# A change to a kernel

A Trainium2 kernel in Tile. Each change is traced through the code before it is run; then its result is given, and at the end why.

## The inputs

From the reference program:

~~~python
D_MODEL = 1024
BATCH = 1
SEQ = 2048
DEPTH = 1
GRID_W = 64
CTX_LEN = 256
MLA_HEADS = 8
MLA_Q_RANK = 256
MLA_KV_RANK = 256
MLA_NOPE = 64
MLA_ROPE = 32
MLA_V = 64
MLA_SCALE = (MLA_NOPE + MLA_ROPE) ** -0.5
Q_BLOCK = 128
RET_HEADS = 4
RET_DK = 128
RET_DV = 128
RET_CHUNK = 128
D_FF = 2816
CONV_WIDTH = 3
ROPE_BASE = 10000.0
EPS = 1e-6
MLA_WIDTH = MLA_HEADS * MLA_V
RET_WIDTH = RET_HEADS * RET_DV
MIX_WIDTH = MLA_WIDTH + RET_WIDTH
IN_SIZES = (MLA_Q_RANK, MLA_KV_RANK, MLA_ROPE, RET_HEADS * RET_DK, RET_HEADS * RET_DK, RET_WIDTH, RET_WIDTH)
IN_SPLITS = tuple(int(v) for v in np.cumsum(IN_SIZES)[:-1])
IN_COLS = int(sum(IN_SIZES))
kernel_name = 'hybrid_mla_retention_dit_block'
_drawn_inputs = setup_inputs
def setup_inputs(seed: int = 0) -> dict:
    key = jax.random.key(seed)
    ks = jax.random.split(key, 21)
    nrm = lambda k, shape, scale: jax.random.normal(k, shape, jnp.float32) * scale
    h = jnp.arange(RET_HEADS, dtype=jnp.float32)
    decay_init = jnp.log(-jnp.log(1.0 - 2.0 ** (-5.0 - h)))
    return {
        'x': nrm(ks[0], (BATCH, SEQ, D_MODEL), 1.0),
        'c': nrm(ks[1], (BATCH, D_MODEL), 1.0),
        'ctx': nrm(ks[2], (BATCH, CTX_LEN, D_MODEL), 1.0),
        'c_ctx': nrm(ks[3], (D_MODEL,), 1.0),
        'w_ada': nrm(ks[4], (DEPTH, D_MODEL, 6 * D_MODEL), 0.5 * D_MODEL ** -0.5),
        'b_ada': nrm(ks[5], (DEPTH, 6 * D_MODEL), 0.02),
        'g_norm1': 1.0 + nrm(ks[6], (DEPTH, D_MODEL), 0.02),
        'w_in': nrm(ks[7], (DEPTH, D_MODEL, IN_COLS), D_MODEL ** -0.5),
        'g_q': 1.0 + nrm(ks[8], (DEPTH, MLA_Q_RANK), 0.02),
        'w_uq': nrm(ks[9], (DEPTH, MLA_Q_RANK, MLA_HEADS * (MLA_NOPE + MLA_ROPE)), MLA_Q_RANK ** -0.5),
        'g_kv': 1.0 + nrm(ks[10], (DEPTH, MLA_KV_RANK), 0.02),
        'w_ukv': nrm(ks[11], (DEPTH, MLA_KV_RANK, MLA_HEADS * (MLA_NOPE + MLA_V)), MLA_KV_RANK ** -0.5),
        'ret_decay': decay_init[None, None, :] + nrm(ks[12], (DEPTH, 2, RET_HEADS), 0.05),
        'g_ret': 1.0 + nrm(ks[13], (DEPTH, RET_WIDTH), 0.02),
        'w_out': nrm(ks[14], (DEPTH, MIX_WIDTH, D_MODEL), MIX_WIDTH ** -0.5),
        'g_norm2': 1.0 + nrm(ks[15], (DEPTH, D_MODEL), 0.02),
        'w_up': nrm(ks[16], (DEPTH, D_MODEL, 2 * D_FF), D_MODEL ** -0.5),
        'conv_w': nrm(ks[17], (DEPTH, CONV_WIDTH, 2 * D_FF), CONV_WIDTH ** -0.5),
        'conv_b': nrm(ks[18], (DEPTH, 2 * D_FF), 0.02),
        'w_down': nrm(ks[19], (DEPTH, D_FF, D_MODEL), D_FF ** -0.5),
        'g_final': 1.0 + nrm(ks[20], (D_MODEL,), 0.02),
    }
def setup_inputs(seed=0):
    import zlib
    import numpy as np
    out = dict(_drawn_inputs(seed))
    spreads = {}
    factors = {'ctx': 3.08,
     'c_ctx': 2.945,
     'g_norm1': 8.0,
     'g_q': 8.0,
     'w_uq': 3.984,
     'g_kv': 8.0,
     'g_ret': 8.0,
     'g_norm2': 8.0,
     'conv_b': 8.0,
     'g_final': 2.947}
    for name, (base, spread) in spreads.items():
        noise = np.random.default_rng([zlib.crc32(name.encode()), seed]).standard_normal(out[name].shape)
        drawn = base * np.exp(spread * noise) if base else spread * noise
        out[name] = __import__('jax').numpy.asarray(drawn.astype(out[name].dtype))
    for name, factor in factors.items():
        out[name] = (out[name] * factor).astype(out[name].dtype)
    return out
~~~

## The kernel

This version passes the check below. Parts that the changes do not touch are left out, as marked.

~~~python
from contextlib import ExitStack
import numpy as np
import concourse.bass as bass
import concourse.tile as tile
from concourse import mybir
from concourse._compat import with_exitstack
F32 = mybir.dt.float32
F32R = mybir.dt.float32r
BF16 = mybir.dt.bfloat16
AF = mybir.ActivationFunctionType
ALU = mybir.AluOpType
AX = mybir.AxisListType
PSUM = bass.MemoryType.PSUM
DRAM = bass.MemoryType.DRAM
P = 128
S = 2048
L = 256
D = 1024
KT = D // P
NT = S // P
NC = L // P
NK = S + L
NKT = NK // P
H = 8
RH = 4
FF = 2816
NF = FF // P
# ... lines 28 to 32 left out
def hybrid_block(ctx: ExitStack, tc: tile.TileContext, x, xT, c, cx, c_ctx, w_ada1, b_ada1, w_ada2, b_ada2, g_norm1,
                 w_mla, w_ret, g_q, w_uq, g_kv, w_ukv, ret_decay, g_ret, w_out, g_norm2, w_up,
# ... lines 35 to 37 left out
    def tpool(**kw):
        if kw.get("space") is not DRAM:
            kw["reuse_waits"] = "tile"
        return tc.tile_pool(**kw)
    const = ctx.enter_context(tpool(name="const", bufs=1))
    small = ctx.enter_context(tpool(name="small", bufs=3))
    dram = ctx.enter_context(tpool(name="dram", bufs=1, space=DRAM))
    def f32(ap):
        return ap.bitcast(F32)
    def dma(o, i):
        nc.sync.dma_start(out=f32(o) if o.dtype == F32R else o, in_=f32(i) if i.dtype == F32R else i)
    def store(o, i):
        act.dma_start(out=f32(o) if o.dtype == F32R else o, in_=f32(i) if i.dtype == F32R else i)
# ... lines 51 to 74 left out
    hT_d = [dt_([P, KT, P], f"hT_d{i}") if i < NT else dt_([P, 2, KT, P], f"hT_d{i}", F32R) for i in range(NT + NC)]
    BLK = [(i * 512, min(512, NK - i * 512)) for i in range(5)]
    qn_d = [[dt_([512, 512], f"qn_d{a}_{b}", F32R) for b in range(4)] for a in range(2)]
    qp_d = [[dt_([256, 512], f"qp_d{a}_{b}", F32R) for b in range(4)] for a in range(2)]
    kn_d = [[dt_([512, n], f"kn_d{a}_{b}", F32R) for b, (_, n) in enumerate(BLK)] for a in range(2)]
    kp_d = [dt_([P, n], f"kp_d{b}", F32R) for b, (_, n) in enumerate(BLK)]
    v_d = [dt_([H, P, n // P, P], f"v_d{b}", F32R) for b, (_, n) in enumerate(BLK)]
    mod_d = dt_([4, D], "mod_d")
    qb_d = [dt_([P, RH, P], f"qb_d{i}") for i in range(NT)]
    kvb_d = [dt_([P, RH, P], f"kvb_d{i}") for i in range(NT)]
    y_d = [dt_([P, 2, RH * P], f"y_d{i}") for i in range(NT)]
    sb0_d = dt_([P, RH, P], "sb0_d")
    ri_d = dt_([H, NT, P], "ri_d")
    oT_d = [dt_([P, S], f"oT_d{t}") for t in range(4)]
    oR_d = dt_([4, P, S], "oR_d")
    xn_d = [dt_([P, D], f"xn_d{i}") for i in range(NT)]
    CHK = [(0, 640, 0), (640, 640, 638), (1280, 768, 1276)]
    CNX = 768
    WSET = (("A1", "A2"), ("S3", "G2"), ("S1", "S4"), ("S2",))
    upw_d = [[dt_([P, len(ks), 2, 512], f"upw_d{f}_{n}", F32R) for n, ks in enumerate(WSET)] for f in range(NF)]
    wo_d = [dt_([P, 2, 2, 512], f"wo_d{t}", F32R) for t in range(KT)]
    dwn_d = [dt_([P, 2, 2, 512], f"dwn_d{f}", F32R) for f in range(NF)]
    h2_d, t_d = [[dt_([P, KT, n + 4], f"{k}_d{c_}") for c_, (_, n, _) in enumerate(CHK)] for k in ("h2", "t")]
    cvp = ctx.enter_context(tpool(name="cvp", bufs=1))
# ... lines 99 to 102 left out
    wmm = wmx.enter_context(tpool(name="wm", bufs=1))
    with ExitStack() as rf:
        wr = {}
        wr[0] = [wmm.tile([P, KT, MW], F32R, name=f"wr0_{a}", tag=f"wm{a}")[:, :, 0:512] for a in range(2)]
        def open_w(j):
            p_ = rf.enter_context(tpool(name=f"wr{j}", bufs=1))
# ... lines 109 to 114 left out
        wp = rf.enter_context(tpool(name="rfw", bufs=1))
# ... lines 116 to 119 left out
        hTp = rf.enter_context(tpool(name="hTp", bufs=3))
        open_w(1)
        xtp = rf.enter_context(tpool(name="xtp", bufs=2))
# ... lines 123 to 141 left out
        def prep(ti):
            xc, rB = ready.pop(ti)
            hs = []
            for b in range(2):
# ... lines 146 to 153 left out
                store(hT_d[ti][:, bs, :], xc[:, bs, :])
                hs.append(hT)
            return hs
        def kv_state(first, kvs):
            for n, kv in enumerate(kvs):
                w = RH // len(kvs)
                for a, d in enumerate((sf, sb0)):
# ... lines 161 to 175 left out
        trp = rf.enter_context(tpool(name="rft", bufs=2, space=PSUM))
        with tpool(name="ada", bufs=1) as ap_, tpool(name="adap", bufs=1, space=PSUM) as pp:
# ... lines 178 to 181 left out
            th = ap_.tile([P, 2, KT], F32, name="th")
            act.activation(th, cv, AF.Tanh, scale=0.5)
            dve.scalar_tensor_tensor(out=sc_, in0=th, scalar=1.0, in1=cv, op0=ALU.add, op1=ALU.mult)
# ... lines 185 to 205 left out
            store(lg.rearrange("p a b -> p (a b)"), bcast(ret_decay))
# ... lines 207 to 214 left out
            po = {(i, j): pp.tile([P, 512], F32, name=f"po{i}{j}") for i in range(NC) for j in (1, 2)}
            pr = {}
            def gemv(b, q):
                if q == 0:
                    pr[b] = pp.tile([P, 512], F32, name="pr", bufs=2)
# ... lines 220 to 227 left out
                for n, (s_, w_) in enumerate(ops):
# ... lines 229 to 231 left out
            def columns(b):
                ts = slice(2 * b, 2 * b + 2)
                rows = ap_.tile([5, 512], F32, name="rows")
                store(rows[4:5, :], b_ada1[b:b + 1, :])
                act.copy(rows[0:4, :], pr.pop(b)[0:4, :])
# ... lines 237 to 274 left out
            for i in range(NC):
                store(hT_d[NT + i], hx[:, :, :, i * P:(i + 1) * P])
# ... lines 277 to 280 left out
                for n in range(2):
                    kv = pp.tile([P, 2, 2, P], F32, name="kv", tag="pr", bufs=2)
                    for h in range(2):
                        kv_mm(kv[:, h], kr, vz, 2 * n + h)
                    kvs.append(kv)
                kv_state(i == 0, kvs)
            store(sb0_d, sb0)
        modp = rf.enter_context(tpool(name="modp", bufs=1))
        open_w(3)
        stp = rf.enter_context(tpool(name="stp", bufs=3))
        wk = rf.enter_context(tpool(name="rf", bufs=1))
        pp = rf.enter_context(tpool(name="rfp", bufs=2, space=PSUM))
# ... lines 293 to 309 left out
        def project(hT, j):
            o = pp.tile([P, 512], F32, name="pj", bufs=3)
# ... lines 312 to 315 left out
        def mod_units(mp):
            for g in range(8):
                cs = slice(g * 512, (g + 1) * 512)
                acg = mp.tile([P, 512], F32, name="acg")
                for t in range(KT):
# ... lines 321 to 327 left out
                    yield
# ... lines 329 to 338 left out
                store(mod_d[g // 2:g // 2 + 1, (g % 2) * 512:(g % 2 + 1) * 512], bg)
# ... lines 340 to 355 left out
        def queries(ti, qr):
# ... lines 357 to 363 left out
            store(qb_d[ti].rearrange("p a b -> p (a b)"), qb)
# ... lines 365 to 381 left out
        def states(kr, vz):
            kvp = pp.tile([P, RH, 2, P], F32, name="kv", bufs=1)
# ... lines 384 to 390 left out
        def scores(qT, kT):
            at = trp.tile([P, 512], F32, name="tr")
            for h in range(RH):
                hs = slice(h * P, (h + 1) * P)
                pe.matmul(at[:, hs], lhsT=kT[:, hs], rhs=qT[:, hs], start=True, stop=True)
            ad = wk.tile([P, RH * P], F32, name="ad")
            dve.tensor_tensor(out=ad, in0=at, in1=dmat.rearrange("p a b -> p (a b)"), op=ALU.mult)
            return ad
        for ti in range(NT):
            hT = nxt
            if ti + 1 < NT:
# ... lines 402 to 404 left out
            if ti + 1 < NT:
# ... lines 406 to 434 left out
            store(kvb_d[ti], kvb)
            if ti + 1 < NT:
                qT, qf = queries(ti, qr)
                ad = scores(qT, kT)
            yp = pp.tile([P, 512], F32, name="yp", bufs=1)
# ... lines 440 to 445 left out
            store(y_d[ti][:, 0, :], yy)
            for h in range(RH if ti + 1 < NT else 0):
# ... lines 448 to 452 left out
            store(y_d[ti][:, 1, :], tg)
    raw = ctx.enter_context(tpool(name="raw", bufs=2, side="right"))
    def slot(tag):
        if tag in ("dst", "th2"):
            return w1.tile([P, D], F32, name=tag)
        return raw.tile([P, D], F32, name=tag, bufs=2 if tag == "ust" else 1)
    WO_ORDER = (4, 5, 6, 7, 0, 1, 2, 3)
    kqx = ExitStack()
    kq = kqx.enter_context(tpool(name="kq", bufs=1, side="right"))
    kp = kq.tile([P, NK], F32R, name="kp")
    ka_first = kq.tile([P, NK], F32R, name="ka_first")
# ... lines 464 to 477 left out
    with tpool(name="mpw", bufs=1) as wmp, tpool(name="mp", bufs=2) as wk, \
            tpool(name="mpp", bufs=2, space=PSUM) as pp:
        groups = [[NT, NT + 1]] + [list(range(a, b)) for a, b in ((0, 4), (4, 8), (8, 12), (12, 14), (14, 16))]
        fetched = {}
        HENG = dve, pool
        def fetch_h(ti):
            hT = wk.tile([P, 2, KT, P], F32R, name="hT")
            tb = None
            if ti >= NT:
# ... lines 487 to 495 left out
        flat = [(g, gi, ti) for g in groups for gi, ti in enumerate(g)]
        fetch_h(flat[0][2])
        wq = [wmp.tile([P, 2, D], F32R, name=f"wq{a}") for a in range(2)]
        wkv = [wmp.tile([P, 2, D], F32R, name=f"wkv{a}") for a in range(2)]
        for w, src in ((wkv, w_ukv), (wq, w_uq)):
# ... lines 501 to 507 left out
        def front(ti):
            hT, tb = fetched.pop(ti)
            pm = pp.tile([P, 2, 512], F32, name="pm")
# ... lines 511 to 515 left out
        def mid(ti, pm, tb, gi, cT, kp4):
# ... lines 517 to 526 left out
            ro = kp4[:, gi]
            if tb is not None:
# ... lines 529 to 535 left out
                pool.tensor_tensor(out=ro, in0=t1.rearrange("p a b -> p (a b)").unsqueeze(1).broadcast_to([P, 4, 32]),
                                   in1=t2.rearrange("p a b c -> p (a b c)").unsqueeze(1).broadcast_to([P, 4, 32]),
                                   op=ALU.add)
            else:
                for b in range(4):
                    dve.tensor_copy(ro[:, b, :].rearrange("p (a b) -> p a b", a=2), kpe)
            return cn
        def back(cn, gi, cT):
            ps = pp.tile([P, 512], F32, name="tr")
# ... lines 545 to 548 left out
        def group_units(g, cT, kp4):
            n = len(g) * P
            t0 = g[0] * P
            lat = g[0] < NT
            tail = g[-1] == NT - 1
            banks, bufs = [], []
            def bank():
                if not tail:
                    return pp.tile([P, 512], F32, name="pj")
                if not banks:
                    pm = pp.tile([P, 2, 512], F32, name="pm")
                    banks.extend([pm[:, 0, :], pm[:, 1, :]])
                return banks.pop(0)
            ps = pp.tile([P, 512], F32, name="tr")
# ... lines 563 to 578 left out
            def put(src, dst, row):
                if tail:
# ... lines 581 to 583 left out
                    hi, lo = bufs.pop(0)
# ... lines 585 to 588 left out
                dma(dst[0][blk][row:row + P, o0:o0 + n], hi[:, 0:n])
                dma(dst[1][blk][row:row + P, o0:o0 + n], lo[:, 0:n])
            for mi in range(4):
                o = proj(wkv, mi * P, 2)
                put(o[:, 0:n], kn_d, mi * P)
                yield
            if lat:
                for mi in range(2):
                    o1 = proj(wq, 512 + mi * P, 0)
# ... lines 598 to 603 left out
                    yield
                    o2 = proj(wq, 768 + mi * P, 0)
# ... lines 606 to 608 left out
                    yield
            for gi, ti in enumerate(g):
# ... lines 611 to 617 left out
                yield
            if not lat:
                return
            for mi in range(4):
                o = proj(wq, mi * P, 0)
                put(o[:, 0:n], qn_d, mi * P)
                yield
        units = iter(())
        cur = {}
        pend = []
        done = None
        for k_, (g, gi, ti) in enumerate(flat):
# ... lines 630 to 636 left out
            if pend:
                pend.pop()()
            take(units, 2)
            cn = mid(ti, pm, tb, gi, cur["cT"], cur["kp4"])
            c_ = cur
            def fin(cn=cn, gi=gi, g=g, c_=c_):
                back(cn, gi, c_["cT"])
            pend.append(fin)
            if gi == len(g) - 1:
                take(units, 99)
                pend.pop()()
                if done is not None and done[0] < 12 or done == groups[0]:
                    load_k(ka_first, 0, done[0] // 4)
                    load_kp(done[0] // 4)
                    if done[0] == 0:
                        load_q(q_first, 0, 0)
                units = group_units(g, c_["cT"], c_["kp4"])
                done = g
        take(units, 4)
        load_k(ka_first, 0, 3)
        load_kp(3)
        take(units, 99)
    wmx.close()
    w0x = ExitStack()
    w0 = w0x.enter_context(tpool(name="at0", bufs=1))
    w1 = w0x.enter_context(tpool(name="at1", bufs=1))
    wo = {}
    OENG = dve
    def load_wo(t, home):
        pl_, tag, bufs = home
        wo[t] = pl_.tile([P, 2, 2, 512], F32R, name=f"wo{t}", tag=tag, bufs=bufs)
        dma(wo[t], wo_d[t])
    def ow_load(ti, oT, xt):
        ts = slice(ti * P, (ti + 1) * P)
        hi, lo = oT
        dma(lo[:, 4:8, :], oR_d[:, :, ts].rearrange("a p t -> p a t"))
        for t in range(4):
            dma(lo[:, t, :], oT_d[t][:, ts])
        dma(xt, x[ts, :])
        for t0, t1 in ((4, 8), (0, 2), (2, 3), (3, 4)) if ti < 2 else ((4, 8), (0, 4)):
            split(hi[:, t0:t1], lo[:, t0:t1], f32(lo[:, t0:t1]), OENG)
    def ow_acc(oT, ps, j, n0, n1):
        for n in range(n0, n1):
# ... lines 680 to 686 stand in the diff
        rbA = w1.tile([P, 4, RH, P], F32, name="rbA")
        rbB = w1.tile([P, 4, RH, P], F32, name="rbB")
        sb = wk.tile([P, RH, P], F32, name="sb", bufs=1)
        dma(sb, sb0_d)
        grB = rbB[:, 3].rearrange("p a b -> p (a b)")
        dma(grB, bcast(g_ret))
        pool.tensor_scalar(out=grB, in0=grB, scalar1=0.5, scalar2=None, op0=ALU.mult)
        def ret_load(ti):
            dma(rbA[:, 0], qb_d[ti])
            dma(rbA[:, 1], kvb_d[ti])
            dma(rbA[:, 2:4].rearrange("p a b c -> p a (b c)"), y_d[ti])
        def ret_back(ti):
            qb = rbA[:, 0]
            kvb = rbA[:, 1]
            yg = rbA[:, 2:4].rearrange("p a b c -> p a (b c)")
            cp = pp.tile([P, 512], F32, name="tr", bufs=4)
            for h in range(RH):
                pe.matmul(cp[:, h * P:(h + 1) * P], lhsT=qb[:, h, :], rhs=sb[:, h, :], start=True, stop=True)
            y = rbB[:, 0]
            yf = y.rearrange("p a b -> p (a b)")
            dve.tensor_tensor(out=yf, in0=cp, in1=yg[:, 0, :], op=ALU.add)
            pool.tensor_tensor(out=sb, in0=sb, in1=gch[:, 1, :].unsqueeze(2).broadcast_to([P, RH, P]), op=ALU.mult)
            pool.tensor_tensor(out=sb, in0=sb, in1=kvb, op=ALU.add)
            pool.tensor_tensor(out=yg[:, 1, :], in0=yg[:, 1, :], in1=grB, op=ALU.mult)
            yield
            st = small.tile([P, RH, 6], F32, name="bst")
            mv = small.tile([P, RH, 2], F32, name="bmv")
            for h in range(RH):
                dve.bn_stats(out=st[:, h, :], in_=y[:, h, :])
                dve.bn_aggr(out=mv[:, h, :], in_=st[:, h, :])
            r = rms_inv(mv[:, :, 1], RH)
            nm = small.tile([P, RH], F32, name="nm")
# ... lines 719 to 722 left out
            yield
            ps = pp.tile([P, 512], F32, name="tr", bufs=4)
            for h in range(RH):
                pe.transpose(ps[:, h * P:(h + 1) * P], y[:, h, :], ident)
            if ti:
                ret_load(ti - 1)
            oT = rbB[:, 1]
            act.copy(oT, ps.rearrange("p (a b) -> p a b", a=RH))
            store(oR_d[:, :, ti * P:(ti + 1) * P].rearrange("a p t -> p a t"), oT)
            yield
        def ret_all():
            ret_load(NT - 1)
            for ti in reversed(range(NT)):
                yield from ret_back(ti)
        CH = BLK
        QW = 512
        QN = QW // P
        state = {}
        def load_kv(h):
            if h == 0:
                ka = ka_first
            else:
                ka = (w0, w1)[h % 2].tile([P, NK], F32R, name=f"ka{h % 2}", bufs=1)
                for b in range(5):
                    load_k(ka, h, b)
            vv = (w0, wk)[h % 2].tile([P, NKT, P], F32R, name=f"vv{h % 2}", bufs=1)
            for b, (o, n) in enumerate(BLK):
                dma(vv[:, o // P:(o + n) // P, :], v_d[b][h])
            return ka, vv
        NI = H * NT
        def fetch(i):
            h, qi = divmod(i, NT)
            if qi == 0:
                state["kv", h] = load_kv(h)
            if qi % QN == 0:
# ... lines 758 to 770 stand in the diff
            c0, cn = CH[ci]
            qs = slice((qi % QN) * P, (qi % QN + 1) * P)
            sc = pps.tile([P, 512], F32, name="sc")
            for a in range(3):
                pe.matmul(sc[:, 0:cn], lhsT=q[:, a, qs], rhs=(ka if a < 2 else kp)[:, c0:c0 + cn],
                          start=(a == 0), stop=(a == 2))
            dve.tensor_scalar(out=p[:, c0:c0 + cn], in0=sc[:, 0:cn], scalar1=SCALE, scalar2=None, op0=ALU.mult,
                              op1=ALU.max, accum_out=mx[:, ci:ci + 1])
        def soft(i):
            h, qi = divmod(i, NT)
            mx = state.pop(("mx", i))
            nb = small.tile([P, 1], F32, name="nb")
            dve.tensor_reduce(out=nb, in_=mx[:, 0:5], op=ALU.max, axis=AX.X, negate=True)
            p = state["p", i]
            b, k = divmod(qi, QN)
            if k == 0:
                state["rs", h, b] = small.tile([P, QN], F32, name="rs")
            act.activation(p, p, AF.Exp, bias=nb, accum_out=state["rs", h, b][:, k:k + 1])
        def inv(h, b):
            rs = state.pop(("rs", h, b))
            dve.reciprocal(rs, rs)
            ps = pp.tile([P, 512], F32, name="tr", bufs=4)
            pe.transpose(ps[0:QN, 0:P], rs, ident)
            rt = wk.tile([QN, P], F32, name="rt")
            dve.tensor_copy(rt, ps[0:QN, 0:P])
            store(ri_d[h, b * QN:(b + 1) * QN, :], rt)
        def inv_load(h, b):
            rB = wk.tile([64, QW], F32, name="rB")
            store(rB, bcast(ri_d[h, b * QN:(b + 1) * QN, :].rearrange("a b -> (a b)"), 64))
            state["rB", h, b] = rB
        def tr(i, ci):
            j = i // 2
            k0, kn = 4 * ci, min(4, NKT - 4 * ci)
            if i % 2 == 0:
                state["pT", j, ci] = (wk.tile([P, 4, 256], F32R, name="ph", bufs=6),
                                      wk.tile([P, 4, 256], F32R, name="pl", bufs=6))
            ph, pl = state["pT", j, ci]
            p = state["p", i]
            ps = pp.tile([P, 512], F32, name="tr", bufs=4)
# ... lines 810 to 813 left out
            if ci == 4:
                state.pop(("p", i))
        def pv(j, ci):
            h, pj = divmod(j, NT // 2)
            ph, pl = state.pop(("pT", j, ci))
            vv = state["kv", h][1]
            if ci == 0:
                state["o", j] = pp.tile([P, 512], F32, name="pv")
            o = state["o", j]
# ... lines 823 to 828 left out
            state.pop(("o", j))
            b, r = divmod(pj, 2)
            if r == 0:
                state["oT"] = wk.tile([64, QW], F32, name="oT")
            oT = state["oT"]
            tmp = wk.tile([64, 256], F32, name="otmp")
            act.copy(tmp, o[64:128, 0:256])
            dve.tensor_tensor(out=oT[:, r * 256:(r + 1) * 256], in0=o[0:64, 0:256], in1=tmp, op=ALU.add)
            if pj == NT // 2 - 1:
                state.pop(("kv", h))
            if r == 0:
                return
            state["fin", h, b] = oT
            if j == NI // 2 - 1:
                out_block(h, b)
        def out_block(h, b):
            oT = state.pop(("fin", h, b))
            pool.tensor_tensor(out=oT, in0=oT, in1=state.pop(("rB", h, b)), op=ALU.mult)
            row = (h % 2) * 64
            store(oT_d[h // 2][row:row + 64, b * QW:(b + 1) * QW], oT)
        def late_weights():
            gt2 = slot("th2")
            dma(gt2, bcast(mod_d[3]))
            late = []
            def put(dst, src, k, cast=pool.tensor_copy):
                n_wp[0] += 1
                third = n_wp[0] % 3 == 0 and state["i"] > NT + 1
                w = (kq.tile([P, 2, 2, 512], F32R, name="wp3", tag="ka_first") if third else
                     w1.tile([P, 2, 2, 512], F32R, name="wp", bufs=2))[:, 0:k]
                src = src.rearrange("p (k f) -> p k f", k=k)
                cast(w[:, :, 0, :], src)
                pool.tensor_tensor(out=w[:, :, 1, :], in0=src, in1=f32(w[:, :, 0, :]), op=ALU.subtract)
# ... lines 861 to 872 stand in the diff
                dma(ra, w_up[f])
                dma(rg, w_up[f + NF])
                h = [slice(0, 512), slice(512, 1024)]
                yield
                put(upw_d[f][0], ra, 2)
                pool.tensor_tensor(out=s[:, h[0]], in0=rg[:, h[0]], in1=rg[:, h[1]], op=ALU.add)
                yield
                pool.tensor_tensor(out=rg[:, h[0]], in0=ra[:, h[0]], in1=rg[:, h[0]], op=ALU.subtract)
                put(upw_d[f][1], rg, 2)
                yield
                pool.tensor_tensor(out=ra[:, h[0]], in0=s[:, h[0]], in1=ra[:, h[0]], op=ALU.subtract)
                pool.tensor_tensor(out=s[:, h[1]], in0=ra[:, h[1]], in1=ra[:, h[0]], op=ALU.subtract)
                put(upw_d[f][2], s, 2, act.copy)
                yield
                put(upw_d[f][3], ra[:, h[0]], 1)
                wd = slot("dst")
                dma(wd, w_down[f * P:(f + 1) * P, :])
                yield
                pool.tensor_tensor(out=wd, in0=wd, in1=gt2, op=ALU.mult)
                put(dwn_d[f], wd, 2, act.copy)
                yield
            for dst, w in late:
                dma(dst, w)
            yield
        WO_FILL = [[(j, n) for n in range(n0, n1) for j in range(2)] for n0, n1 in ((0, 1), (1, 4), (4, 8))]
        def first_wo(i, k):
            j, n = WO_FILL[i][k]
            ow_acc(oT0, wps[j], j, n, n + 1)
# ... lines 901 to 907 stand in the diff
        for i in range(NI + 3):
            if i + 1 < NI:
                fetch(i + 1)
            todo = []
            if i < NI:
                todo += [(c, qk, i, c) for c in range(5)]
            if 0 <= i - 2 < NI:
                todo += [(c + 0.5, tr, i - 2, c) for c in range(5)]
            j = (i - 3) // 2
            if i >= 3 and j < NI // 2:
                if i % 2:
                    todo += [(3.7, pv, j, 0), (4.7, pv, j, 1)]
                else:
                    todo += [(0.7, pv, j, 2), (1.7, pv, j, 3), (2.7, pv, j, 4)]
            if i % QN == 2 and i > 2:
                todo += [(1.2, inv_load, *divmod((i - 3) // QN, NT // QN))]
            if i % QN == 3 and i > 6:
                todo += [(0.4, out_block, *divmod((i - 7) // QN, NT // QN))]
            if i == NI:
                wps = [pps.tile([P, 512], F32, name="sc") for _ in range(2)]
            if i >= NI:
                todo += [(6 * (i == NI) + 0.2 + 0.5 * n, first_wo, i - NI, n) for n in range(len(WO_FILL[i - NI]))]
            for _, f_, a_, b_ in sorted(todo, key=lambda v: v[0]):
                f_(a_, b_)
            if i < NI:
                soft(i)
            if i % QN == 1 and 1 < i <= NI + 1:
                inv(*divmod((i - 2) // QN, NT // QN))
# ... lines 936 to 942 stand in the diff
            for m in range(KT):
                if n == (2, 3, 4, 5, 8, 9, 13, 13)[m]:
                    load_wo(WO_ORDER[m], WO_HOME[m])
            if n == 8:
                mB = [w1.tile([P, D], F32, name="mB0", tag="gtB")]
                dma(mB[0], bcast(mod_d[1]))
                g2B = slot("dst")
                dma(g2B, bcast(g_norm2))
                oT0 = kq.tile([P, 2, KT, P], F32R, name="oT0", tag="ka_first")
                xt0 = kq.tile([P, D], F32, name="xt0", tag="q_first")
                ow_load(0, (oT0[:, 0], oT0[:, 1]), xt0)
                oT0 = oT0[:, 0], oT0[:, 1]
            if i == NI - 1:
                oT1 = kq.tile([P, 2, KT, P], F32R, name="oT1", tag="kp")
                oT1 = oT1[:, 0], oT1[:, 1]
        for j in range(2):
            js = slice(j * 512, (j + 1) * 512)
            dve.tensor_tensor(out=xt0[:, js], in0=wps[j], in1=xt0[:, js], op=ALU.add)
    HK = KT // 2
    upp = ctx.enter_context(tpool(name="upp", bufs=1, space=PSUM))
    uw = {}
    USEQ = [(f, k) for _ in CHK for f in range(NF) for k in ("A1", "S1", "S2", "S3", "G2", "A2", "S4")]
    UHOME = []
    n_uw = [0]
    def up_load(n=1):
        for _ in range(n):
            m = n_uw[0]
            if m == len(USEQ):
                return
            n_uw[0] += 1
            f, k = USEQ[m]
            pl_, tag, bufs = UHOME[m % len(UHOME)]
            w = pl_.tile([P, 2, HK, P], F32R, name=tag, tag=tag, bufs=bufs)
            n = next(n for n, ks in enumerate(WSET) if k in ks)
            dma(w.rearrange("p a k f -> p a (k f)"), upw_d[f][n][:, WSET[n].index(k)])
            uw[f, k] = w
    TK = ("X", "T1", "T2", "T3", "T4", "V", "W")
    def up_sums(c_, k, va, vb):
        nh = CHK[c_][1] // 2 + 2
        dma(va, h2_d[c_][:, k, :])
        dma(vb, h2_d[c_][:, HK + k, :])
        x, y, v, w = va[:, 0:nh], va[:, nh:], vb[:, 0:nh], vb[:, nh:]
        for o, i0, i1 in ((x, y, x), (y, w, y), (w, w, x), (v, v, w)):
            pool.tensor_tensor(out=o, in0=i0, in1=i1, op=ALU.subtract)
        store(t_d[c_][:, k, :], va)
        store(t_d[c_][:, HK + k, :], vb)
    def tok_load(T, c_, k, pl_, tags=None):
        nh = CHK[c_][1] // 2 + 2
        d, r, h = {"X": (h2_d, 0, 0), "V": (h2_d, 1, 0), "W": (h2_d, 1, 1), "T1": (t_d, 0, 0), "T3": (t_d, 0, 1),
                   "T4": (t_d, 1, 0), "T2": (t_d, 1, 1)}[k]
        T[k] = [pl_.tile([P, HK, nh], F32R, name=f"{k}{a}", tag=tags[a] if tags else f"{k}{a}") for a in range(2)]
        dma(T[k][1], d[c_][:, r * HK:(r + 1) * HK, h * nh:(h + 1) * nh])
    def tok_split(T, k):
        split(T[k][0], T[k][1], f32(T[k][1]), TENG[TK.index(k)])
    def up_tokens():
        pl_ = tp0
        nh = CHK[0][1] // 2 + 2
        T = {}
        def tile(k, a, dt=F32R, name=None):
            return pl_.tile([P, HK, nh], dt, name=name or f"{k}{a}", tag=f"{k}{a}")
        def sp(k, src, eng):
            split(T[k][0], T[k][1], src, eng)
        x, y, w = tile("T4", 0, F32, "rx"), tile("T4", 1, F32, "ry"), tile("T2", 0, F32, "rw")
        v = [slot("ust").rearrange("p (t n) -> p t n", t=2)[:, :, 0:nh] for _ in range(2)]
        def put(b, ps, a0, a1, o):
            for h in range(2):
                c0, c1 = max(a0, h * nh), min(a1, (h + 1) * nh)
                if c0 < c1:
                    src = ps[:, :, c0 - o:c1 - o]
                    ds = slice(c0 - h * nh, c1 - h * nh)
                    if b == 0:
                        dve.tensor_copy((x, y)[h][:, :, ds], src)
                    elif h:
                        act.copy(w[:, :, ds], src)
                    else:
                        for n in range(2):
                            act.copy(v[n][:, :, ds], src[:, 2 * n:2 * n + 2])
        def op(o, a, b):
            dve.tensor_tensor(out=o, in0=a, in1=b, op=ALU.subtract)
        def steps():
            for k in ("X", "T1", "T3", "V", "W"):
                T[k] = [tile(k, a) for a in range(2)]
            sp("X", x, pool)
            yield
            sp("W", w, dve)
            yield
# ... lines 1029 to 1031 left out
            yield
# ... lines 1033 to 1035 left out
            yield
            sp("T3", y, pool)
            yield
# ... lines 1039 to 1041 left out
            yield
            T["T2"] = [tile("T2", a) for a in range(2)]
            sp("T2", x, pool)
            yield
# ... lines 1046 to 1049 left out
            yield
        return T, steps(), put
    def prod(ps, w, t, nh):
        for k in range(HK):
            for a, b in ((0, 0), (0, 1), (1, 0)):
                pe.matmul(ps[:, 0:nh], lhsT=w[:, a, k, :], rhs=t[b][:, k, :],
                          start=(k == 0 and a == b), stop=(k == HK - 1 and a == 1))
    n_up = [-1]
    def up_bank():
        n_up[0] += 1
        n = n_up[0] % 6
        return UPS[n // 3].tile([P, 512], F32, name=f"u{n}", bufs=1)
    SUM0 = 4
    TENG = (dve, pool, dve, pool, dve, pool, dve)
    COVER = 0
    NX = 4
    with tpool(name="owp", bufs=1) as wp, tpool(name="ow", bufs=2) as wk, \
            tpool(name="owps", bufs=2, space=PSUM) as pp:
        def ow_in(ti, oT=None):
            if oT is None:
                oT = [wk.tile([P, KT, P], F32R, name=f"oT{a}") for a in range(2)]
            xt = wk.tile([P, D], F32, name="xt")
            ow_load(ti, oT, xt)
            return oT, xt
        in1 = ow_in(1, oT1)
        in2 = ow_in(2)
        mB.append(wp.tile([P, D], F32, name="mB1"))
        dma(mB[1], bcast(mod_d[2]))
        dve.scalar_tensor_tensor(out=mB[1], in0=mB[1], scalar=1.0, in1=g2B, op0=ALU.add, op1=ALU.mult)
        def ow_mm(ti, oT, xt):
            for j in range(2):
                js = slice(j * 512, (j + 1) * 512)
                ps = pp.tile([P, 512], F32, name="op", bufs=3)
                ow_acc(oT, ps, j, 0, KT)
                dve.tensor_tensor(out=xt[:, js], in0=ps, in1=xt[:, js], op=ALU.add)
            return xt
        def ow_fin(ti, xt):
            store(xn_d[ti], xt)
            junk = wk.tile([P, D], BF16, name="junk", bufs=1)
# ... lines 1089 to 1095 stand in the diff
        def ow_tr(ti, o, pp=pp, wk=wk, tags=("tr", "hT")):
            for b in range(2):
                ps = pp.tile([P, 512], F32, name=tags[0])
                for j in range(4):
                    t = 4 * b + j
                    pe.transpose(ps[:, j * P:(j + 1) * P], o[:, t * P:(t + 1) * P], ident)
                ps = ps.rearrange("p (a b) -> p a b", a=4)
                hT = None
                for c_, (_, n, l0) in enumerate(CHK):
                    a0, a1 = max(ti * P, l0), min(ti * P + P, l0 + n + 4)
                    if a0 >= a1:
                        continue
                    if c_ == 0:
                        put0(b, ps, a0, a1, ti * P)
                        continue
                    if hT is None:
                        hT = wk.tile([P, 512], F32, name=tags[1]).rearrange("p (a b) -> p a b", a=4)
                        if b:
                            act.copy(hT, ps)
# ... lines 1115 to 1121 stand in the diff
        UHOME += [(uwp, f"w{n}", 1) for n in range(5)] + [(raw, "ust", 2)] * 2
        cw = uwp.tile([P, 2 * NF, 4], F32, name="cw")
        dma(cw, conv_w)
        dve.tensor_scalar(out=cw[:, 0:NF, :], in0=cw[:, 0:NF, :], scalar1=0.5, scalar2=None, op0=ALU.mult)
        t0x = ExitStack()
        tp0 = t0x.enter_context(tpool(name="tp0", bufs=1, side="right"))
        TT, tk, put0 = up_tokens()
# ... lines 1129 to 1141 stand in the diff
        UPS = upp, pp
        sx = ctx_sx.enter_context(tpool(name="sx", bufs=1))
        def sx_tile(a, dt=F32):
            return sx.tile([P, HK, CNX // 2 + 2], dt, name=f"sx{a}", tag=f"sx{a}")
        UHOME += [(w1, f"wx{n}", 1) for n in range(NX)]
        up_load(NX)
        junk = w1.tile([P, 512], BF16, name="junk")
        def conv(f, u, W, y0, cn):
            y = w1.tile([P, CNX + 8], F32, name="ya" if f < NF else "yg")
            pool.memset(y[:, 1:2], 0.0)
            pool.memset(y[:, W + 2:W + 3], 0.0)
            act.activation(y[:, 2:2 + W], u, AF.Identity, bias=cw[:, f, 3:4], scale=cw[:, f, 1:2])
            dve.scalar_tensor_tensor(out=y[:, 3:3 + W], in0=u, scalar=cw[:, f, 0:1], in1=y[:, 3:3 + W],
                                     op0=ALU.mult, op1=ALU.add)
            dve.scalar_tensor_tensor(out=y[:, 1:1 + W], in0=u, scalar=cw[:, f, 2:3], in1=y[:, 1:1 + W],
                                     op0=ALU.mult, op1=ALU.add)
            return y[:, 2 + y0:2 + y0 + cn]
        def pair(f, T, W, y0, cn, nxt, fill, tail, zs, hook):
            nh = W // 2
            ug = w1.tile([P, CNX + 4], F32, name="ug")[:, 0:W]
            ua = wk.tile([P, CNX + 4], F32, name="ua")[:, 0:W]
            g1, g2, a1, a2 = ug[:, 0:nh], ug[:, nh:W], ua[:, 0:nh], ua[:, nh:W]
            def step(k, t):
                ps = up_bank()[:, 0:nh]
                prod(ps, uw.pop((f, k)), T[t], nh)
                return ps
            def prep(k):
                up_load()
            def add(o, p_, i):
                dve.tensor_tensor(out=o, in0=p_, in1=i, op=ALU.add)
            act.copy(g1, step("A1", "X"))
            prep("A1")
# ... lines 1174 to 1199 left out
            yg = conv(NF + f, ug, W, y0, cn)
            th = slot("th")[:, 0:cn]
            act.activation(th, yg, AF.Tanh, scale=0.5)
# ... lines 1203 to 1206 left out
            def tail():
                dve.scalar_tensor_tensor(out=th, in0=th, scalar=1.0, in1=yg, op0=ALU.add, op1=ALU.mult)
                ya = conv(f, ua, W, y0, cn)
                dve.tensor_tensor(out=th, in0=th, in1=ya, op=ALU.mult)
                z = [wk.tile([P, CNX], F32R, name=f"z{a}", bufs=4)[:, 0:cn] for a in range(2)]
                split(z[0], z[1], th)
                zs[f] = z
            return tail
        def down(ch, acc, fs, zs, j):
# ... lines 1216 to 1218 left out
            for f in fs:
                w = wk.tile([P, 2, 512], F32R, name="dw", bufs=4)
                dma(w, dwn_d[f][:, j])
                ws.append((w[:, 0, :], w[:, 1, :]))
# ... lines 1223 to 1225 left out
            last = fs[-1] == NF - 1 and j == 1
            if fs[-1] == NF - 1:
                if ch < 2:
                    gfB[j] = wk.tile([P, 512], F32, name="dst", bufs=2)
# ... lines 1230 to 1232 left out
            yield
            for ti in range(cn // P):
                ts = slice(ti * P, (ti + 1) * P)
                d = pp.tile([P, 512], F32, name="d")
                for n_, (z, w) in enumerate((zs[f], w) for f, w in zip(fs, ws)):
                    mm3(d, (z[0][:, ts], z[1][:, ts]), w, n_ == 0, n_ == len(fs) - 1)
                dve.tensor_tensor(out=acc[:, ti, js], in0=acc[:, ti, js], in1=d, op=ALU.add)
                if fs[-1] == NF - 1:
# ... lines 1241 to 1246 left out
                yield
        def final(tt, a, ms):
# ... lines 1249 to 1254 left out
            if tt < NT - 1:
# ... lines 1256 to 1259 left out
        units = []
        cur = [iter(())]
        gfB = {}
        ms = w1.tile([P, 2 * CNX // P], F32, name="msf")
        def queue(*a):
            for j in range(2):
                units.append(down(*a, j))
                if len(units) == 1:
                    next(units[0])
        def nxt_unit():
            for _ in cur[0]:
                pass
            cur[0] = units.pop(0) if units else iter(())
            if units:
                next(units[0])
        def fill(k):
            if k < FILL:
                next(cur[0], None)
        tail = int
        for ch, (t0, cn, l0) in enumerate(CHK):
            W = cn + 4
            acc = None
            zs = {}
            TN = {}
            def hook(i):
                if ch == 0 and f == NF - 1:
                    tok_load(TN, 1, TK[i], tp0)
                    if i > 1:
                        tok_split(TN, TK[i - 2])
            for f in range(NF):
                if ch == 1 and f == 10:
                    tok_load(TN, 2, "X", sx, ("sx0", "sx1"))
                    tok_split(TN, "X")
# ... lines 1293 to 1299 stand in the diff
                    queue(ch, acc, [f - 2, f - 1], zs)
                if f > 2 or ch:
                    nxt_unit()
                tail = pair(f, TT, W, t0 - l0, cn, nxt, fill, tail, zs, hook)
                if ch == 0 and SUM0 <= f < SUM0 + 8:
                    c_, k = 1 + (f - SUM0) // 4, (f - SUM0) % 4
                    up_sums(c_, k, *[sx_tile(m).rearrange("p a b -> p (a b)")[:, 0:CHK[c_][1] + 4] for m in range(2)])
            queue(ch, acc, [NF - 2, NF - 1], zs)
            tail()
            tail = int
            if ch == 0:
                for k in TK[5:]:
                    tok_split(TN, k)
            if ch == 1:
                t0x.close()
                tp1 = ctx.enter_context(tpool(name="tp1", bufs=1, side="right"))
                for k in TK[1:]:
                    tok_load(TN, 2, k, tp1)
                for k in TK[1:]:
                    tok_split(TN, k)
                    next(cur[0], None)
            if ch < 2:
                TT = TN
                for _ in range(COVER):
                    nxt_unit()
                    for _ in cur[0]:
                        pass
            else:
                while units:
                    nxt_unit()
                for _ in cur[0]:
                    pass
# ... lines 1332 to 1351 left out
    return rope_q, rope_k, rope_r, np.ascontiguousarray(rconst.astype(f)), np.eye(P, dtype=f)
def _arrange(inp):
# ... lines 1354 to 1366 left out
    arr = [
        ("x", a["x"][0]), ("xT", a["x"][0].reshape(NT, P, KT, P).transpose(0, 3, 2, 1)), ("c", a["c"][0]), ("cx", a["ctx"][0]), ("c_ctx", a["c_ctx"]),
# ... lines 1369 to 1373 left out
        ("w_out", a["w_out"][0]), ("g_norm2", a["g_norm2"][0]), ("w_up", a["w_up"][0].reshape(KT, P, 2 * NF, P).transpose(2, 1, 0, 3).reshape(2 * NF, P, D)),
        ("conv_w", np.concatenate([a["conv_w"][0], a["conv_b"]], 0).reshape(4, 2 * NF, P).transpose(2, 1, 0)), ("w_down", a["w_down"][0]),
# ... lines 1376 to 1379 left out
def kernel(**inputs):
# ... lines 1381 to 1384 left out
    for name, a in _arrange(inputs):
        arrays[f"in_{name}_dram"] = a
        args.append(nc.dram_tensor(f"in_{name}_dram", a.shape, mybir.dt.from_np(a.dtype), kind="ExternalInput").ap())
    args.append(nc.dram_tensor("out_0_dram", (S, D), F32, kind="ExternalOutput").ap())
# ... lines 1389 to 1392 left out
~~~

## The check

Each version is built for the chip and then run in the instruction-level simulator with its race detector on. The run must end, and the outputs must be finite and agree with the reference within bounds. A version can fail by a data race, a semaphore race, a deadlock, NaN or inf, wrong values, a read of memory that it has not written, or a refusal by the build. The simulator fills memory that was never written with NaN and refuses most reads of bytes that still belong to an earlier tile. Tile gives a tile its slot at its first write; tiles of one tag take their slots in the order in which the code first writes them, while other ready work may be reordered; a deadlock over slots is found when the kernel is built. The race detector takes semaphore waits and drains, with what follows from them, as order. Queue order serves between TensorE's matmuls and transposes, except in the row-tile case below; on another engine it does not order a compute instruction's write after an earlier compute instruction's read, whatever the distance. It also counts as data races, when nothing orders them, two engines on one PSUM bank and 32-partition quadrant, reads included; two matmuls from different row tiles of one tiling mode into one bank and quadrant; and two Pool instructions in which different Q7 cores both read or both write the same 16 partitions, the cores being counted from each operand's start partition. A wait on an engine's compute instruction covers its earlier compute instructions. Most reads of SBUF or PSUM bytes last written under another tensor's name are refused, padding included.

## Change 1, to the kernel above

~~~diff
--- before.py
+++ after.py
@@ -680,7 +680,7 @@
             t = WO_ORDER[n]
             mm3(ps, (oT[0][:, t, :], oT[1][:, t, :]),
                 (wo[t][:, j, 0, :], wo[t][:, j, 1, :]), n == 0, n == KT - 1)
-    with tpool(name="at", bufs=2) as wk, \
+    with tpool(name="at", bufs=2) as wk, tpool(name="atq", bufs=2) as wq, \
             tpool(name="atp", bufs=1, space=PSUM) as pp, tpool(name="ats", bufs=3, space=PSUM) as pps:
         gtB = w1.tile([P, D], F32, name="gtB")
         dma(gtB, bcast(mod_d[0]))
@@ -758,13 +758,13 @@
                 if i == 0:
                     state["q", 0] = q_first
                 else:
-                    state["q", i // QN] = wk.tile([P, 3, QW], F32R, name="qp")
+                    state["q", i // QN] = wq.tile([P, 3, QW], F32R, name="qp")
                     load_q(state["q", i // QN], h, qi // QN)
         def qk(i, ci):
             h, qi = divmod(i, NT)
             if ci == 0:
                 state["mx", i] = small.tile([P, 8], F32, name="mx")
-                state["p", i] = (wk, wk, w1)[i % 3].tile([P, NK], F32, name=f"p{i % 3}", bufs=1)
+                state["p", i] = (wq, wq, w1)[i % 3].tile([P, NK], F32, name=f"p{i % 3}", bufs=1)
             ka = state["kv", h][0]
             q = state["q", i // QN]
             mx, p = state["mx", i], state["p", i]
@@ -861,12 +861,20 @@
                 late.append((dst, w))
                 if len(late) > 1:
                     dma(*late.pop(0))
-            for t in WO_ORDER:
-                ro = slot("ust")
-                dma(ro, w_out[t * P:(t + 1) * P, :])
-                yield
+            raws = []
+            def raw_wo(n):
+                if n < KT:
+                    raws.append(slot("ust"))
+                    dma(raws[n], w_out[WO_ORDER[n] * P:(WO_ORDER[n] + 1) * P, :])
+            raw_wo(0)
+            raw_wo(1)
+            yield
+            for n, t in enumerate(WO_ORDER):
+                ro = raws[n]
                 dve.tensor_tensor(out=ro, in0=ro, in1=gtB, op=ALU.mult)
                 put(wo_d[t], ro, 2, act.copy)
+                yield
+                raw_wo(n + 2)
                 yield
             for f in range(NF):
                 ra, rg, s = slot("ust"), slot("ust"), slot("th")
@@ -901,7 +909,7 @@
         rets = ret_all()
         n_wp = [0]
         prep = late_weights()
-        prepped, n_prep = 0, 2 * KT + 6 * NF + 1
+        prepped, n_prep = 0, 2 * KT + 6 * NF + 2
         WO_HOME = (w0, "ka0", 1), (w0, "vv0", 1), (w1, "rbA", 1), (w1, "rbB", 1), (w1, "wp", 2), (w1, "wp", 2), \
             (w1, "ka1", 1), (w1, f"p{(NI - 3) % 3}", 1)
         fetch(0)
@@ -936,7 +944,7 @@
             if i >= 4 and i % 2 == 0:
                 next(rets, None)
             state["i"] = i
-            while prepped < n_prep * (i - 1) // (NI - 18) and prepped < n_prep:
+            while prepped < n_prep * (i - 3) // (NI - 20) and prepped < n_prep:
                 next(prep, None)
                 prepped += 1
             n = i - (NI - 14)
@@ -1089,7 +1097,7 @@
             ms = small.tile([P, 1], F32, name="ms")
             act.activation(junk, xt, AF.Square, scale=D ** -0.5, accum_out=ms)
             r = rms_inv(ms, 1)
-            o = slot(("th2", "th")[ti % 2])
+            o = slot(("th", "dst", "th2")[ti % 3])
             dve.scalar_tensor_tensor(out=o, in0=xt, scalar=r[:, 0:1], in1=mB[1], op0=ALU.mult, op1=ALU.mult)
             pool.tensor_tensor(out=o, in0=o, in1=mB[0], op=ALU.add)
             return o
@@ -1115,7 +1123,7 @@
                         else:
                             dve.tensor_copy(hT, ps)
                     store(h2_d[c_][:, 4 * b:4 * b + 4, a0 - l0:a1 - l0], hT[:, :, a0 - ti * P:a1 - ti * P])
-        pend = ow_fin(0, xt0)
+        pend = [ow_fin(0, xt0)]
         x_ = ow_mm(1, *in1)
         kqx.close()
         uwp = ctx.enter_context(tpool(name="uwp", bufs=1, side="right"))
@@ -1129,13 +1137,15 @@
         for ti in range(1, NT):
             if ti > 1:
                 x_ = ow_mm(ti, *(in2 if ti == 2 else ow_in(ti)))
-            ow_tr(ti - 1, pend)
-            pend = ow_fin(ti, x_)
+            if ti > 1:
+                ow_tr(ti - 2, pend.pop(0))
+            pend.append(ow_fin(ti, x_))
             if 6 <= ti < 10:
                 next(tk)
                 next(tk)
             if ti == 12:
                 up_load(7)
+        ow_tr(NT - 2, pend.pop(0))
     w0x.close()
     with tpool(name="ffc", bufs=1) as w1, tpool(name="ff", bufs=2) as wk, ExitStack() as ctx_sx, \
             tpool(name="ffp", bufs=2, space=PSUM) as pp:
@@ -1293,7 +1303,7 @@
                 nxt = f + 1 if f < NF - 1 else 0 if ch < 2 else None
                 FILL = 6 if f < 4 else cn // P + 1
                 if ch == 0 and f == 1:
-                    ow_tr(NT - 1, pend, pp, wk, ("d", "dst"))
+                    ow_tr(NT - 1, pend.pop(0), pp, wk, ("d", "dst"))
                 if f % 2 == 0 and f > 1:
                     if f == 2:
                         acc = w1.tile([P, CNX // P, D], F32, name="acc")
~~~

### Trace

1. The hunks, in order.
   - The `at` block opens a second SBUF pool `atq`, bound to `wq`.
   - `qp` and `p0`/`p1` move from `wk` to `wq`; `p2` stays in `w1`.
   - `late_weights` loads `w_out` through a list `raws` of "ust" tiles (`raw`, 2 slots), two ahead, with one extra yield.
   - `n_prep` goes from `2 * KT + 6 * NF + 1` to `+ 2`.
   - The pacing changes from `(i - 1) // (NI - 18)` to `(i - 3) // (NI - 20)`.
   - `ow_fin` rotates its result over "th", "dst", "th2" instead of "th2", "th".
   - `pend` becomes a list, and `ow_tr` runs two tiles behind `ow_fin` instead of one. An `ow_tr(NT - 2, ...)` is added after the loop, and the `ow_tr(NT - 1, ...)` in the ff block pops the list.

2. The pool split. Can `WO_HOME` lose its tile? It names `(w1, f"p{(NI - 3) % 3}", 1)`; NI = 8 * 16 = 128 and 125 % 3 = 2, so this is `p2`, still in `w1`. The tags `qp` (2 buffers) and `p0`, `p1` (1 each) keep their sizes, so the sum over `at` and `atq` equals the old `at`. `wq` was a list of weights that `group_units` closes over, but the last `take(units, 99)` stands before `wmx.close()`, so no generator reads the rebound name. Closed.

3. `late_weights`, the "ust" slots. The first `next` runs `raw_wo(0)` and `raw_wo(1)`, filling both slots. For n = 0, `ro = raws[0]`, a DVE multiply, `put`, yield, then `raw_wo(2)`: the third tile takes slot 0, whose readers (the `act.copy` and the Pool subtract inside `put`) are already written in the code. In a middle trip, n = 3, `raw_wo(5)` takes the slot of `raws[3]` in the same way. For n = 6 and 7, `raw_wo(8)` and `raw_wo(9)` fail `n < KT` and do nothing. Then `ra, rg` ask for two "ust" tiles whose predecessors have all their readers behind them. No cycle.

4. The count of yields. 1 before the loop, 2 per tile for 8 tiles, 6 per f for 22, and 1 at the end: 1 + 16 + 132 + 1 = 150. `n_prep` is 16 + 132 + 2 = 150. The last `next` flushes `late` before its yield, so all weight stores are issued.

5. The pacing. At i = 2 the product is negative and the loop does not run. At i = 4, 150 // 108 = 1. The count reaches 150 at i = 111, the same i at which the old formula reached 149 (i - 1 = 110). `gtB` is retagged for `mB0` and `g2B` takes "dst" at n = 8, which is i = 122, after the generator ended. `load_wo` starts at n = 2, i = 116, also after. Closed.

6. The rotation in `ow_fin`. Does "dst" for ti = 1 overwrite `g2B`? `g2B` is read by the `scalar_tensor_tensor` into `mB[1]`, written before `ow_fin(0, xt0)`, so its last reader precedes the new owner. "th2" last held `gt2`, read only in the generator. At trip ti, `ow_fin(ti)` takes the slot of ti - 3, whose `ow_tr` ran in trip ti - 1. In the last trip 15 % 3 = 0, so tile 15 lies in "th", in the pool `raw`, which outlives `w0x.close()`; the old choice for 15 was also "th". Tiles 13 and 14 sit in "dst" and "th2" of the closed `at1`, but both are transposed before the close. Closed.

7. The list. ti = 1: no transpose, `pend` = [0, 1]. ti = 2: `ow_tr(0)`, append 2. ti = 8: `ow_tr(6)`, append 8. ti = 15: `ow_tr(13)`, append 15, leaving [14, 15]. After the loop 14 is popped, and at `f == 1` 15 is popped. Every tile is transposed once and under the right index.

8. Who consumes what `ow_tr` writes inside the loop? `ow_tr` calls `put0(b, ps, a0, a1, ti * P)` for chunk 0, filling `x`, `y`, `w`, `v`; the generator `tk` reads them. Its pacing is unchanged: `if 6 <= ti < 10:` two `next(tk)`. Does each step still follow all its writers?
   Chunk 0 is `(0, 640, 0)`, so `a1 = min(ti * P + P, 644)`. Tiles 0 to 4 cover columns 0 to 639, and tile 5 gives a0 = 640, a1 = 644, which is not empty. So `ow_tr(5)` is a writer of chunk 0. With nh = 640 // 2 + 2 = 322, half 1 covers columns 322 to 643.

9. Tile 5 in `put`. For h = 1, c0 = max(640, 322) = 640, c1 = min(644, 644) = 644, and `ds` = 318:322. With b = 0 this writes `y[:, :, 318:322]`; with b = 1 it reaches `act.copy(w[:, :, ds], src)`, so `w[:, :, 318:322]`. In the printed lines nothing else writes those four columns of `w`; the tile comes from `tile("T2", 0, F32, "rw")` and has no memset.

10. The trip ti = 6. The old code ran `ow_tr(5, pend)` and then the two `next(tk)`. The new code runs `ow_tr(4, pend.pop(0))`, `ow_fin(6, x_)`, then the two steps; `ow_tr(5)` comes only in trip 7.
    The first `next` runs `sp("X", x, pool)`. `x` is half 0, columns 0 to 321, filled by tiles 0, 1 and 2. That step is safe.
    The second runs `sp("W", w, dve)`, which is `split(T["W"][0], T["W"][1], w)` over the whole [P, 4, 322] tile. Columns 318 to 321 of `w` have no writer yet in program order.

11. Could scheduling save it? Tile takes dependencies from the order in which accesses are traced: the split is traced before the copy of tile 5, so the copy becomes a write after the read, and waits for it. The read is thus fixed before its producer on every schedule.

12. What lies in those bytes? `tp0` is on the right side and opens after `kqx.close()`, and `uwp` before it is on the right too. The bytes are either never written (NaN) or last written under a `kq` tile's name, which the check refuses to read. Placement is not printed, but both cases are a read of bytes this tile has not written. The body of `split` is left out; its calls pass the whole source, so its first instruction reads those columns.

13. The other steps. At ti = 7 `ow_tr(5)` has run, so `y` is complete before the later steps, such as `sp("T3", y, pool)`. For chunks 1 and 2 `h2_d` goes through DRAM and is read at `SUM0` = 4 in the ff block, after `ow_tr(NT - 1)` at f = 1. Nothing further there.

14. Weighing. The pool split, the prefetch, the yield count and the slot rotation close. The delay of `ow_tr` by one trip, without a matching move of `6 <= ti < 10`, makes `sp("W", w, dve)` read four columns of `w` before `ow_tr(5)` writes them, on every schedule. The forecast is a failure by a read of unwritten or foreign bytes; NaN in the result would only be its consequence if the read itself were let through.

Verdict before the run: it reads memory that it has not written, or goes out of bounds (chance of passing: 4 in 100).

### Result

The version read memory that it had not written, or went out of bounds.

~~~text
RuntimeError: Attempt to read data for sbuf tensor rw_21180 (id: 2505) accessed memory that's potentially conflicting with
  - cn_7250 (line 522, id: 913)
  - oT_20552 (line 832, id: 2445)
  - pl_20747 (line 806, id: 2468)
  - oT_20906 (line 832, id: 2484)
~~~

## Trying a fix

Steps 9 to 12 found it: `rw_21180` is `w`, read before `ow_tr(5)` fills it. The numbers 522, 806 and 832 belong to the earlier owners `cn`, `pl` and `oT`; `pl` and `oT` are `wk` tiles of the `at` block, not `kq` ones. The `tk` window must move one trip.

~~~diff
--- before.py
+++ after.py
@@ -1141,5 +1141,5 @@
                 ow_tr(ti - 2, pend.pop(0))
             pend.append(ow_fin(ti, x_))
-            if 6 <= ti < 10:
+            if 7 <= ti < 11:
                 next(tk)
                 next(tk)
~~~

In trip 7 `ow_tr(5)` now precedes both `next(tk)`, so `x`, `y`, `w` and `v` are complete. Four trips of two steps still run all eight yields, ending at ti = 10, before `up_load(7)` at ti = 12 takes the "ust" slots. No tile or space total changes. The remaining risk is a fault elsewhere that the refused read hid; the traced slots and counts close, so passing is likely. Chance of passing: 88 in 100.

The patched version passed the check.

The run confirms that moving the window to `if 7 <= ti < 11:` puts the writes of tile 5 before the first step, and that nothing hidden behind the refused read fails the check. The patched version was not run on a chip. It cures the fault and keeps every part of the change; the eight steps end one trip later, at ti = 10, which leaves one trip less before `up_load(7)`. The printed lines show no second place to mend.

## Why change 1 failed

The deciding rule comes from the check: most reads of bytes last written under another tensor's name are refused. Tile takes dependencies from the order in which accesses are traced, so the write of the bytes that a step reads must be traced before that step. Before the change, `ow_tr(ti - 1, pend)` ran tile 5 in trip 6, ahead of both steps; only that placement protected the read. A chip would be harmed too: by the code, the split takes stale bytes into `T["W"]`, and the later copy comes after that read. That was not run.

The trace in hindsight. The forecast was right. Steps 9 and 10 decided it. Recounted, 150 yields, trip 111, the three-slot rotation and the 0–643 token span hold, and the passing run fits them.

Step 12 is false in "last written under a `kq` tile's name", as the try says. The message also bears on its open choice: at least some of the bytes were foreign.

Step 12 admitted that placement and the body of `split` are not printed, and step 13 passed over generator steps partly left out.

To carry over. When a producer in a software-pipelined loop is delayed by a trip, recompute the trip numbers of every consumer paced by the loop index, counting halo columns that come from one tile further on.
